# A change to a kernel

A Trainium2 kernel in Tile for eight cores. Each change is traced through the code before it is run; then its result is given, and at the end why.

## The inputs

From the reference program:

~~~python
D_MODEL = 2048
BATCH = 1
SEQ = 256
DEPTH = 2
N_META = 16
ATTN_HEADS = 16
ATTN_HEAD_DIM = 64
ATTN_WIDTH = ATTN_HEADS * ATTN_HEAD_DIM
Q_BLOCK = 128
CONV_WIDTH = D_MODEL - ATTN_WIDTH
CONV_K = 3
PROJ_WIDTH = 3 * ATTN_WIDTH + ATTN_HEADS + 3 * CONV_WIDTH
S5_GROUP = 16
S5_GROUPS = D_MODEL // S5_GROUP
S5_STATE = 64
S5_MIN_DECAY = 1e-4
S5_DT_MIN = 1e-3
S5_DT_MAX = 1e-1
FFN_HIDDEN = int(math.ceil(8 * D_MODEL / 3 / 256) * 256)
NORM_EPS = 1e-6
N_EVEN = (DEPTH + 1) // 2
N_ODD = DEPTH // 2
kernel_name = "fox_shortconv_s5_hybrid_trunk"
~~~

The reference program's inputs, by name, type and shape, before any split over the cores:

~~~text
x: bfloat16 [1, 256, 2048]
meta_tokens: bfloat16 [16, 2048]
norm_g: bfloat16 [2, 4, 2048]
ab_w_in: bfloat16 [1, 2048, 6160]
ab_b_f: bfloat16 [1, 16]
ab_conv_w: bfloat16 [1, 3, 1024]
ab_conv_b: bfloat16 [1, 1024]
ab_w_o: bfloat16 [1, 2048, 2048]
s5_a_re: bfloat16 [1, 128, 64]
s5_a_im: bfloat16 [1, 128, 64]
s5_log_step: bfloat16 [1, 128]
s5_b_re: bfloat16 [1, 128, 64, 16]
s5_b_im: bfloat16 [1, 128, 64, 16]
s5_c_re: bfloat16 [1, 128, 16, 64]
s5_c_im: bfloat16 [1, 128, 16, 64]
s5_d: bfloat16 [1, 2048]
s5_w_glu1: bfloat16 [1, 2048, 2048]
s5_w_glu2: bfloat16 [1, 2048, 2048]
ffn_w_gate: bfloat16 [2, 2048, 5632]
ffn_w_up: bfloat16 [2, 2048, 5632]
ffn_w_down: bfloat16 [2, 5632, 2048]
~~~

## The kernel

This version passes the check below. Parts that the changes do not touch are left out, as marked.

~~~python
import numpy as np
from concourse import mybir, bass
from concourse.masks import make_identity
AF = mybir.ActivationFunctionType
ALU = mybir.AluOpType
AX = mybir.AxisListType
BF = mybir.dt.bfloat16
F32 = mybir.dt.float32
AXES = ("core_a", "core_b", "hbm")
L = 272
LR = 256
NCH = 34
LNEXP = "natural_log_exp_and_others"
EPS = 1e-6
def input_shard_spec():
    ax = AXES
    return {
# ... lines 18 to 21 left out
        "s5_a_re": (None, ax, None),
        "s5_a_im": (None, ax, None),
        "s5_log_step": (None, ax),
# ... lines 25 to 28 left out
        "s5_d": (None, ax),
        "s5_w_glu1": (None, None, ax),
        "s5_w_glu2": (None, None, ax),
        "ffn_w_gate": (None, None, ax),
        "ffn_w_up": (None, None, ax),
# ... lines 34 to 40 stand in the diff
        c[:, 128 + g] = (p // 16 == g)
# ... lines 42 to 47 stand in the diff
    return c, e
def kernel(tc, ins, outs):
    nc = tc.nc
    V, S, P, T, SY = nc.vector, nc.scalar, nc.gpsimd, nc.tensor, nc.sync
    GROUP = [list(range(8))]
    out = outs[0]
    def tt(eng, o, a, b, op):
        return eng.tensor_tensor(out=o, in0=a, in1=b, op=op)
    def mul(eng, o, a, b):
        return tt(eng, o, a, b, ALU.mult)
    def add(eng, o, a, b):
        return tt(eng, o, a, b, ALU.add)
    def sub(eng, o, a, b):
        return tt(eng, o, a, b, ALU.subtract)
    def ts(eng, o, a, s1, op0, s2=None, op1=None):
        if op1 is None:
            return eng.tensor_scalar(out=o, in0=a, scalar1=s1, scalar2=None, op0=op0)
        return eng.tensor_scalar(out=o, in0=a, scalar1=s1, scalar2=s2, op0=op0, op1=op1)
    def stt(o, a, s, b, op0, op1):
        return V.scalar_tensor_tensor(out=o, in0=a, scalar=s, in1=b, op0=op0, op1=op1)
    def act(o, a, f, **kw):
        return S.activation(out=o, in_=a, func=f, **kw)
    import contextlib
    stack = contextlib.ExitStack()
    with stack:
        cp = stack.enter_context(tc.sbuf_pool(name="const", bufs=1))
        wp = stack.enter_context(tc.sbuf_pool(name="wts", bufs=1))
        dp = stack.enter_context(tc.sbuf_pool(name="wdp", bufs=1))
        hp = stack.enter_context(tc.sbuf_pool(name="hp", bufs=1))
        ap_ = stack.enter_context(tc.sbuf_pool(name="acts", bufs=1))
        def big(tag, name, shape, dt=BF):
            return ap_.tile(shape, dt, name=name, tag="big" + tag, bufs=1)
# ... lines 80 to 86 stand in the diff
            return ap_.tile(shape, dt, name=name, tag="c1", bufs=6)
        pp = stack.enter_context(tc.psum_pool(name="ps", bufs=1))
        def acc(name, dt=F32):
            return pp.tile([128, 512], dt, name=name, tag="acc", bufs=6)
# ... lines 91 to 97 stand in the diff
        xj = big("B", "xj", [128, 2, 2048])
        xt = [x01[:, 0, :], x01[:, 1, :], xj[:, 0, :]]
        junk = xj[:, 1, :]
        x = ins["x"][0]
        glt = cp.tile([128, 128], BF, name="glt")
        SY.dma_start(out=xt[2][0:16, :], in_=x[240:256, :])
        SY.dma_start(out=xt[0][0:16, :], in_=ins["meta_tokens"][:, :])
        SY.dma_start(out=xt[0][16:128, :], in_=x[0:112, :])
        SY.dma_start(out=glt[:], in_=ins["norm_g"].rearrange("l n (k p) -> (l n k) p", p=128))
        SY.dma_start(out=xt[1][:, :], in_=x[112:240, :])
        carr, earr = _consts()
        ctab = nc.inline_tensor(carr)
        etab = nc.inline_tensor(earr)
        cst = cp.tile([128, carr.shape[1]], F32, name="cst")
        selst = cp.tile([24, 3, 128], F32, name="selst")
# ... lines 113 to 118 stand in the diff
        colb = {"q": 0, "k": 1024, "v": 2048, "gc": 3072 + 16 + 1024, "xc": 3072 + 16 + 2048, "gb": 3072 + 16}
        slot = {"q": (0, 0), "k": (0, 1), "v": (1, 0), "gc": (1, 1), "xc": (2, 0), "gb": (2, 1)}
        def load_in(n):
# ... lines 122 to 131 stand in the diff
        cwc = cp.tile([128, 4], BF, name="cwc")
        SY.dma_start(out=cwc[:, 0:3], in_=ins["ab_conv_w"][0].rearrange("j c -> c j"))
        SY.dma_start(out=cwc[:, 3:4], in_=ins["ab_conv_b"].rearrange("o c -> c o"))
# ... lines 135 to 149 stand in the diff
            for r in range(2):
                SY.dma_start(out=bw[64 * r:64 * r + 64, ri], in_=bv[r])
        cw_in = cp.tile([128, 2, 2, 64], BF, name="cw_in")
        for ri, n in enumerate(("s5_c_re", "s5_c_im")):
            SY.dma_start(out=cw_in[:, ri], in_=ins[n][0].rearrange("(t g) h p -> (g h) t p", t=2))
        dcol = cp.tile([128, 2], BF, name="dcol")
        SY.dma_start(out=dcol[:], in_=ins["s5_d"][0].rearrange("(t p) -> p t", p=128))
        g13b = cp.tile([128, 256], BF, name="g13b")
        def load_ffn(l):
            wgu = wp.tile([128, 16, 1408], BF, name=f"wgu{l}", tag="wgu")
# ... lines 160 to 181 stand in the diff
        P.tensor_copy(out=identf[:], in_=identb[:])
        onesf = cp.tile([128, 128], F32, name="onesf")
        V.memset(onesf[:], 1.0)
        maskb = cp.tile([128, 128], BF, name="maskb")
        invd = cp.tile([8, 128], F32, name="invd")
# ... lines 187 to 192 left out
            V.memset(e3[:, i, i:i + 1], 1.0)
        epsc = cp.tile([128, 1], F32, name="epsc")
        V.memset(epsc[:], EPS)
        ones1 = f1("ones1", [2, L])
        V.memset(ones1[:], 1.0)
# ... lines 198 to 203 stand in the diff
        act(junk[:], xt[0][:], AF.Square, accum_out=ssx[:, 0:1])
        act(junk[:], xt[1][:], AF.Square, accum_out=ssx[:, 1:2])
# ... lines 206 to 211 stand in the diff
        T.transpose(gps[:, 0:128], glt[:], identb[:])
        V.tensor_copy(out=G[:].rearrange("p a b -> p (a b)"), in_=gps[:, 0:128])
        xg2 = big("B", "xg2", [128, 16, L])
        for kk in range(0, 16, 2):
            tp = pp.tile([128, 2, L], BF, name="tp", tag="acc", bufs=6)
            for j in range(2):
                k = kk + j
                for i, n in ((0, 128), (1, 128), (2, 16)):
                    T.transpose(tp[:, j, i * 128:i * 128 + n], xt[i][:n, k * 128:(k + 1) * 128], identb[:n, :n])
            for j in range(2):
                ts(V, u0[:, kk + j, :], tp[:, j, :], G[:, 0, kk + j:kk + j + 1], ALU.mult)
            S.copy(out=xT[:, kk:kk + 2, :], in_=tp[:])
        def proj(w, c0, m, name):
            ps = acc(name)
            for k in range(16):
                T.matmul(ps[:m, 0:L], lhsT=w[:, k, c0:c0 + m], rhs=u0[:, k, :], start=(k == 0), stop=(k == 15))
            return ps
        def wsl(n):
            i, h = slot[n]
            return w8[i], h * 128
        qT = hb("qT")
        kT = hb("kT")
        vT = hb("vT")
        qps = proj(*wsl("q"), 128, "qps")
        r0p = msc("r0p")
        for i, n in ((0, 128), (1, 128), (2, 16)):
            dg = f1("dg", [128, 128])
            ts(V, dg[:n, :n], identf[:n, 0:n], rcx[:n, i:i + 1], ALU.mult)
            T.matmul(r0p[:, i * 128:i * 128 + n], lhsT=onesf[:n, :], rhs=dg[:n, :n], start=True, stop=True)
# ... lines 241 to 257 stand in the diff
        ts(V, zf[:], zf[:], bfc[:], ALU.add)
        az = f1("az", [2, L])
        act(az[:], zf[:], AF.Abs)
        act(az[:], az[:], AF.Exp, scale=-1.0)
# ... lines 262 to 270 stand in the diff
        mul(V, gg[:, 1, :], Go[:, 5, :], Go[:, 6, :])
        QT = ((0, 128), (128, 128), (256, 16))
        sps = [acc("sps0"), acc("sps1"), acc("sps2a"), acc("sps2b")]
        def sview(qt, hh):
            q0, qn = QT[qt]
            kn = q0 + qn
            return sps[2 + hh][:qn, 0:kn] if qt == 2 else sps[hh][:qn, q0:q0 + kn]
        for qt, (q0, qn) in enumerate(QT):
            kn = q0 + qn
            for hh in range(2):
# ... lines 281 to 301 stand in the diff
        vtok = ap_.tile([128, 3, 128], BF, name="vtok")
        S.copy(out=vtok[:, 0:2, :].rearrange("p a b -> p (a b)"), in_=vtp[:, 0:256])
        S.copy(out=vtok[0:16, 2, :], in_=vtp[0:16, 256:384])
        for pe, sm in pes:
            qn = QT[pes.index((pe, sm))][1]
            kn = sum(QT[pes.index((pe, sm))])
            V.reciprocal(out=sm[:qn], in_=sm[:qn])
            for hh in range(2):
                ts(V, pe[:qn, hh, :kn], pe[:qn, hh, :kn], sm[:qn, hh:hh + 1], ALU.mult)
        pT = ap_.tile([128, 2, 3, L], BF, name="pT", tag="GD", bufs=1)
        for qt, (q0, qn) in enumerate(QT):
            kn = q0 + qn
            pe = pes[qt][0]
            tps = msc("tps", BF)
            tv = tps[:, 0:2 * (qt + 1) * qn].rearrange("p (h b q) -> p h b q", h=2, b=qt + 1)
            for hh in range(2):
                for kb in range(qt + 1):
                    kbn = min(128, kn - kb * 128)
                    T.transpose(tv[:kbn, hh, kb, :], pe[:qn, hh, kb * 128:kb * 128 + kbn], identb[:qn, :qn])
            nb = min(qt + 1, 2)
            V.tensor_copy(out=pT[:, :, 0:nb, q0:kn], in_=tv[:, :, 0:nb, :])
            if qt == 2:
                V.tensor_copy(out=pT[:16, :, 2, q0:kn], in_=tv[:16, :, 2, :])
        oT = hb("oT")
        ops = acc("ops")
        for hh in range(2):
            b0 = 64 * hh
            for kb, (k0, kbn) in enumerate(QT):
                T.matmul(ops[b0:b0 + 64, k0:L], lhsT=vtok[:kbn, kb, b0:b0 + 64], rhs=pT[:kbn, hh, kb, k0:L],
                         start=(kb == 0), stop=(kb == 2), skip_group_check=True)
        gcs = f1("gcs")
        zc = f1("zc", [128, L + 2])
        P.memset(zc[:, 0:2], 0.0)
        cwf = cp.tile([128, 4], F32, name="cwf")
        P.tensor_copy(out=cwf[:], in_=cwc[:])
# ... lines 337 to 342 stand in the diff
        ts(V, cv[:], zc[:, 0:L], cwf[:, 0:1], ALU.mult, cwf[:, 3:4], ALU.add)
        stt(cv[:], zc[:, 1:L + 1], cwf[:, 1:2], cv[:], ALU.mult, ALU.add)
        stt(cv[:], zc[:, 2:L + 2], cwf[:, 2:3], cv[:], ALU.mult, ALU.add)
        mul(V, cv[:], cv[:], r0b[:])
        ps = proj(*wsl("gb"), 128, "gbps")
        cT = hb("cT")
        mul(V, cT[:], ps[:, 0:L], cv[:])
        agA = ap_.tile([128, 16, L], BF, name="agA")
        agM = ap_.tile([128, 8, 2, L], BF, name="agM")
        agH0 = hp.tile([128, 44, L], BF, name="agH0", offset=0)
        agS = [ap_.tile([24, L], F32, name=f"agS{i}") for i in range(5)]
        agF = ap_.tile([128, 8, 2], F32, name="agF")
        def fl3(a):
            return a.rearrange("p a b c -> p a (b c)")
        def rstd_from(ps_ap, n, name, hcopy=None):
            r = f1(name)
            ln = f1("ln")
            act(ln[:, 0:n], ps_ap, AF.Ln, bias=epsc[:])
            if hcopy is not None:
                act(hcopy[:, 0:n], ln[:, 0:n], AF.Exp, scale=-0.5)
            act(r[:, 0:n], ln[:, 0:n], AF.Exp, scale=-0.5)
            return r
        def colsum(srcs, n, name):
            st = pp.tile([1, 512], F32, name=name, tag="ms", bufs=2)
# ... lines 367 to 371 left out
        def bcast_sum(ag, n, name):
            ps = pp.tile([128, 512], F32, name=name, tag="ms", bufs=2)
# ... lines 374 to 377 left out
        def mixer_out(cc, sems, mps, n, base, agm, agsA, agsB, gi, base_u, hown, pre, extra=None):
# ... lines 379 to 384 left out
            i0 = ag_send(cc, agm[:, :, 0, 0:n], mgg[:, 0, 0:n], sems[0], "R p f -> S p R f")
            sb = colsum([msq[:, t, 0:n] for t in range(2)], n, pre + "cs")
            i1 = ag_send(cc, agsA[0:8, 0:n], sb[0:1, 0:n], sems[1], "R p f -> S (R p) f")
            i2 = ag_send(cc, agm[:, :, 1, 0:n], mgg[:, 1, 0:n], sems[2], "R p f -> S p R f")
# ... lines 389 to 411 left out
            i3 = ag_send(cc, agsB[0:8, 0:n], sb2[0:1, 0:n], sems[3], "R p f -> S (R p) f")
# ... lines 413 to 419 left out
        def ffn_hidden(cc, sems, u2, r2, n, wgu, agH, pre, extra=None):
# ... lines 421 to 424 left out
            def finish(t, gp, up):
# ... lines 426 to 436 left out
                if t < 5:
                    dst = agH[:, 8 * t:8 * t + 8, 0:n]
                    incs.append((ag_send(cc, dst, hd[:, 0:n], sems[t], "R p f -> S p R f"), dst))
                else:
                    dst = agH[:, 40:44, 0:n]
                    incs.append((ag_send(cc, dst, hd[:64, 0:n], sems[t], "R (a p) f -> S (R p) a f", a=4), dst))
            head = [(acc(pre + "g"), acc(pre + "u")) for _ in range(2)]
# ... lines 444 to 457 left out
                    for k in KORD:
                        mm(up, 768 + 128 * t, k)
                finish(t, gp, up)
                if extra:
                    extra()
# ... lines 463 to 602 stand in the diff
            def pwh(r, n, h):
                return pw[:, r, 0:n, 4 * h:4 * h + 4].unsqueeze(3).to_broadcast([128, n, 4, 16])
            def vh(a, r, n, h):
                return a[:, r, 4 * h:4 * h + 4].unsqueeze(1).to_broadcast([128, n, 4, 16])
            E = V
            bbp = cp.tile([128, 2, 8, 32], BF, name="bbp")
            for r in range(2):
                ts(E, bbp[:, :, :, 16 * r:16 * r + 16], bb[:], padm[:, r:r + 1], ALU.mult)
            for src, n, dst in ((bb, 8, WT), (CT, 9, GD)):
                for ri in range(2):
                    for h in range(2):
                        hs = slice(4 * h, 4 * h + 4)
                        ta = f2("ta", [128, 9, 4, 16])
                        tb2 = f2("tb2", [128, 9, 4, 16])
                        mul(E, ta[:, 0:n], pwh(0, n, h), vh(src, ri, n, h))
                        mul(E, tb2[:, 0:n], pwh(1, n, h), vh(src, 1 - ri, n, h))
                        if dst is WT:
                            wa, wb = [a[:, 0:n].rearrange("p n q h -> p (n q) h").unsqueeze(2).to_broadcast([128, 32, 2, 16]) for a in (ta, tb2)]
                            tt(E, WT[:, ri, h].rearrange("p n q r h -> p (n q) r h"), wa, wb, ALU.add if ri else ALU.subtract)
                        elif ri == 0:
                            sub(E, dst[:, ri, :, hs, :], ta[:, 0:n], tb2[:, 0:n])
                        else:
                            stt(fl3(dst[:, ri, :, hs, :]), fl3(ta[:, 0:n]), -1.0, fl3(tb2[:, 0:n]), ALU.mult, ALU.subtract)
# ... lines 626 to 633 left out
            for tt_ in range(2):
                for ri in range(2):
                    for dh in range(2):
                        wps = msc("wps", BF)
                        for d in range(4):
                            T.transpose(wps[:, d * 128:(d + 1) * 128], WT[:, ri, tt_, 4 * dh + d].rearrange("p q r h -> p (q r h)"), identb[:])
                        mul(V, WTT[:, tt_, ri, 4 * dh:4 * dh + 4], wps[:, 0:512].rearrange("p (a b) -> p a b", a=4), mw)
                        yield
            KB = ap_.tile([128, 2, 8, 8, 16], BF, name="KB")
            for tt_ in range(2):
                kps = msc("kps2")
                for qq in range(4):
                    q = tt_ * 4 + qq
                    for ri in range(2):
                        T.matmul(kps[32 * qq:32 * qq + 32, 0:128], lhsT=bbp[:, ri, q, :], rhs=GD[:, ri, 0:8, q, :],
                                 start=(ri == 0), stop=(ri == 1), tile_position=(0, 32 * qq))
                kv = kps[:, 0:128].rearrange("p (d h) -> p d h", d=8).unsqueeze(2).to_broadcast([128, 8, 8, 16])
                mv = maskg.unsqueeze(1).unsqueeze(3).to_broadcast([128, 8, 8, 16])
                mul(V, KB[:, tt_], kv, mv)
                k0 = KB[:, tt_, 0].rearrange("p a b -> p (a b)")
                dcf = c1("dcf", [128, 1])
                V.tensor_copy(out=dcf[:], in_=dcol[:, tt_:tt_ + 1])
                stt(k0, identf, dcf[:], k0, ALU.mult, ALU.add)
                yield
            res.extend((CW, WTT, KB))
        outsA = [agA[:], agM[:], agS[0][:], agS[1][:]]
        with tc.collective(replica_groups=GROUP, shared_outs=outsA, sems=6) as cc:
# ... lines 661 to 667 stand in the diff
            def step(n=1):
                for _ in range(n):
                    next(gen, None)
            cc.wait_inc(sm_[1], i1, acquire=[agA[:, 0:8, :]])
            mp = [acc(f"mp{t}") for t in range(2)]
            for k in range(8):
                for t in range(2):
                    T.matmul(mp[t][:, 0:L], lhsT=wo[:, k, 128 * t:128 * t + 128], rhs=agA[:, k, :], start=(k == 0), stop=False)
            cc.wait_inc(sm_[0], i0, acquire=[agA[:, 8:16, :]])
            for t in range(2):
                for k in range(8, 16):
                    T.matmul(mp[t][:, 0:L], lhsT=wo[:, k, 128 * t:128 * t + 128], rhs=agA[:, k, :], start=False, stop=(k == 15))
            def base0(ra, re, t):
                return xg2[:].rearrange("p (r t) f -> p r t f", t=2)[:, ra:re, t, :]
            u2, h1, r2, shh = mixer_out(cc, sm_[2:6], [mp[t][:, 0:L] for t in range(2)], L, None, agM, agS[0], agS[1], 0, base0, xown[:], "a",
                                    lambda: step(2))
        with tc.collective(replica_groups=GROUP, shared_outs=[agH0[:], agS[2][:]], sems=7) as cc:
# ... lines 685 to 687 left out
            for k in range(44):
                for t in range(2):
                    T.matmul(fp[t][:, 0:L], lhsT=wd0[:, k, 128 * t:128 * t + 128], rhs=agH0[:, k, :], start=(k == 0), stop=(k == 43))
                if k % 3 == 2:
                    step()
            for _ in gen:
                pass
            CW, WTT, KB = s5res
            glu = []
# ... lines 697 to 707 stand in the diff
                ts(V, fg[:, t, :], fp[t][:, 0:L], Go[:, 3, t:t + 1], ALU.mult)
                act(fsq[0][:, t, :], fp[t][:, 0:L], AF.Square)
                mul(V, fsq[1][:, t, :], fg[:, t, :], h1[:, t, :])
                act(fsq[2][:, t, :], fp[t][:, 0:L], AF.Square, scale=Go[:, 3, t:t + 1])
            st3 = pp.tile([3, 512], F32, name="st3", tag="ms", bufs=2)
            n_ = 0
            for i in range(3):
                for t in range(2):
                    T.matmul(st3[0:3, 0:L], lhsT=e3[:, i, :], rhs=fsq[i][:, t, :], start=(n_ == 0), stop=(n_ == 5))
                    n_ += 1
            s3 = f1("s3", [3, L])
            V.tensor_copy(out=s3[:], in_=st3[0:3, 0:L])
            i3 = ag_send(cc, agS[2][:], s3[:], sm_[6], "R p f -> S (R p) f")
            cc.wait_inc(sm_[6], i3, acquire=[agS[2][:]])
            sps3 = [acc(f"s3p{i}") for i in range(3)]
            for i in range(3):
                T.matmul(sps3[i][:, 0:L], lhsT=selst[:, i, :], rhs=agS[2][:], start=True, stop=True)
            r5 = rstd_from(sps3[0][:, 0:L], L, "r5")
            s6 = f1("s6")
            mul(V, s6[:], sps3[2][:, 0:L], r5[:])
            stt(s6[:], sps3[1][:, 0:L], 2.0, s6[:], ALU.mult, ALU.add)
            mul(V, s6[:], s6[:], r5[:])
            add(V, s6[:], s6[:], shh[:])
# ... lines 731 to 739 left out
            for t in range(2):
                ts(V, h2g[:, t, :], h2[:, t, 16:], Go[:, 6, t:t + 1], ALU.mult)
# ... lines 742 to 745 left out
        i4 = ag_send(cc, agR[:], h2g[:], cc.sems[5], "R p t f -> S p R t f")
        S.preload_act_table_set("gelu_apprx_tanh_and_others")
# ... lines 748 to 750 left out
        for t_ in range(2):
            for ri in range(2):
                for j in range(8):
                    for qq in range(4):
                        T.matmul(spv[qq][:, ri, t_, :], lhsT=WTT[32 * qq:32 * qq + 32, t_, ri, 7 - j, :],
                                 rhs=u6v[32 * qq:32 * qq + 32, t_, :, j], start=(j == 0), stop=(j == 7), tile_position=(32 * qq, 0))
        yp = [acc(f"yp{t}") for t in range(2)]
        ypv = [yp[t][:, 0:L].rearrange("p (c j) -> p c j", j=8) for t in range(2)]
        for t in range(2):
            for d in range(8):
                T.matmul(ypv[t][:, :, d:8], lhsT=KB[:, t, d].rearrange("p a b -> p (a b)"), rhs=u6v[:, t, :, 0:8 - d],
                         start=(d == 0), stop=False, skip_group_check=True)
        pq = [f2(f"pq{i}", [128, 2, 8, 33]) for i in range(2)]
# ... lines 764 to 770 stand in the diff
        sub(V, vv[:, 1], pq[0][:, 1], pq[1][:, 0])
        zz = f2("zz", [128, 2, 8, 33])
        fl = lambda a: a.rearrange("p a b c -> p (a b c)")
        V.tensor_tensor_scan(out=fl(zz[:]), data0=fl(MD[:]), data1=fl(vv[:]), initial=0.0, op0=ALU.mult, op1=ALU.add)
# ... lines 775 to 782 stand in the diff
            t_, qq = q // 4, q % 4
            for j in range(8):
                for ri in range(2):
                    T.matmul(ypv[t_][32 * qq:32 * qq + 32, :, j], lhsT=CW[:, ri, j, q, :], rhs=xs_[:, ri, q, :],
                             start=False, stop=(q % 4 == 3 and j == 7 and ri == 1), tile_position=(0, 32 * qq), skip_group_check=True)
        gl = f1("gl", [128, 2, LR], BF)
        for t in range(2):
            act(gl[:, t, :], yp[t][:, 16:L], AF.Gelu_apprx_tanh)
        S.preload_act_table_set(LNEXP)
        agG = agA[:, :, 0:LR].rearrange("p (r t) f -> p r t f", t=2)
        sm_ = cc.sems
        i0 = ag_send(cc, agG[:, :, 0, :], gl[:, 0, :], sm_[0], "R p f -> S p R f")
        i5 = ag_send(cc, agG[:, :, 1, :], gl[:, 1, :], sm_[6], "R p f -> S p R f")
        cc.wait_inc(sm_[0], i0, acquire=[agG[:, :, 0, :]])
        zp = [[acc(f"zp{w}{t}") for t in range(2)] for w in range(2)]
        m1 = f2("m1", [128, 2, LR])
        for k in KORD[:8]:
            for t in range(2):
                for w in range(2):
                    T.matmul(zp[w][t][:, 0:LR], lhsT=glu[w][:, k, 128 * t:128 * t + 128], rhs=agA[:, k, 0:LR], start=(k == 0), stop=False)
# ... lines 803 to 815 left out
        u4, h3, r4, _ = mixer_out(cc, sm_[1:5], [m1[:, t, :] for t in range(2)], LR, None, agM, agS[3], agS[4], 1, base1, h2[:, :, 16:], "b")
# ... lines 817 to 859 left out
~~~

## The check

Each version is built for the chip and then run in the instruction-level simulator with its race detector on. The run must end, and the outputs must be finite and agree with the reference within bounds. A version can fail by a data race, a semaphore race, a deadlock, NaN or inf, wrong values, a read of memory that it has not written, or a refusal by the build. The simulator fills memory that was never written with NaN and refuses most reads of bytes that still belong to an earlier tile. Tile gives a tile its slot at its first write; tiles of one tag take their slots in the order in which the code first writes them, while other ready work may be reordered; a deadlock over slots is found when the kernel is built. The race detector takes semaphore waits and drains, with what follows from them, as order. Queue order serves between TensorE's matmuls and transposes, except in the row-tile case below; on another engine it does not order a compute instruction's write after an earlier compute instruction's read, whatever the distance. It also counts as data races, when nothing orders them, two engines on one PSUM bank and 32-partition quadrant, reads included; two matmuls from different row tiles of one tiling mode into one bank and quadrant; and two Pool instructions in which different Q7 cores both read or both write the same 16 partitions, the cores being counted from each operand's start partition. A wait on an engine's compute instruction covers its earlier compute instructions. Most reads of SBUF or PSUM bytes last written under another tensor's name are refused, padding included.

## Change 1, to the kernel above

~~~diff
--- before.py
+++ after.py
@@ -34,7 +34,7 @@
         "ffn_w_down": (None, None, ax),
     }
 def _consts():
-    c = np.zeros((128, 128 + 8 + 2 + 128), np.float32)
+    c = np.zeros((128, 266 + 42), np.float32)
     p = np.arange(128)
     c[:, 0:128] = np.where(p[None, :] <= p[:, None], 0.0, -1e30)
     for g in range(8):
@@ -42,6 +42,8 @@
     for a in range(2):
         c[:, 136 + a] = (p // 64 == a)
     c[:, 138:266] = ((p[:, None] % 32) // 16 == p[None, :] // 64)
+    c[:, 266:275] = np.arange(9)
+    c[:, 275:308] = 8.0 * np.arange(1, 34)
     e = np.zeros((24, 3, 128), np.float32)
     for i in range(3):
         e[i::3, i] = 1.0 / 2048.0
@@ -80,7 +82,7 @@
         def f2(name, shape=None, dt=F32):
             return ap_.tile(shape or [128, 2, L], dt, name=name, tag="f2", bufs=5)
         def f1(name, shape=None, dt=F32):
-            return ap_.tile(shape or [128, L], dt, name=name, tag="f1", bufs=14)
+            return ap_.tile(shape or [128, L], dt, name=name, tag="f1", bufs=13)
         def hb(name, shape=None, dt=BF):
             return ap_.tile(shape or [128, L], dt, name=name, tag="hb", bufs=8)
         def c1(name, shape, dt=F32):
@@ -91,7 +93,20 @@
         def msc(name, dt=F32):
             return pp.tile([128, 512 if dt == F32 else 1024], dt, name=name, tag="ms", bufs=2)
         stack.enter_context(tc.manual_schedule())
+        wj = cp.tile([128, 512], BF, name="wj")
+        def warm(n):
+            ps = msc("warm")
+            for _ in range(n):
+                T.matmul(ps[:, :], lhsT=wj[:, 0:128], rhs=wj[:, :], start=True, stop=True)
+        V.memset(wj[:], 0.0)
         pid = nc.partition_id()
+        chain = []
+        SYNC = mybir.DependencyInfo(mybir.DependencyClass.Sync, mybir.DependencyReason.DATA)
+        def ld(out, in_, w=3):
+            i = SY.dma_start(out=out, in_=in_)
+            if len(chain) >= w:
+                tc.add_manual_dep(i.ins, chain[-w].ins.name, SYNC, reason="bounded loads")
+            chain.append(i)
         x01 = big("A", "x01", [128, 2, 2048])
         xT = big("D", "xT", [128, 16, L])
         u0 = big("C", "u0", [128, 16, L])
@@ -113,6 +128,7 @@
         maskg = cst[:, 128:136]
         padm = cst[:, 136:138]
         maskw = cst[:, 138:266]
+        nvec = cst[:, 266:308]
         wi = ins["ab_w_in"][0].rearrange("(k p) c -> p k c", p=128)
         wfg = cp.tile([128, 16, 2], BF, name="wfg")
         w8 = [dp.tile([128, 16, 256], BF, name=f"win{i}", offset=8192 * i) for i in range(3)]
@@ -122,10 +138,17 @@
             i, h = slot[n]
             SY.dma_start(out=w8[i][:, :, h * 128:(h + 1) * 128], in_=wi[:, :, bass.ds(pid * 128 + colb[n], 128)])
         load_in("q")
-        load_in("k")
         SY.dma_start(out=wfg[:], in_=wi[:, :, bass.ds(pid * 2 + 3072, 2)])
         bfc = cp.tile([2, 1], BF, name="bfc")
         SY.dma_start(out=bfc[:], in_=ins["ab_b_f"].rearrange("o h -> h o"))
+        s5ab = cp.tile([16, 128], BF, name="s5ab")
+        SY.dma_start(out=s5ab[0:8, :], in_=ins["s5_a_re"][0].rearrange("(q r) p -> q (r p)", r=2))
+        SY.dma_start(out=s5ab[8:16, :], in_=ins["s5_a_im"][0].rearrange("(q r) p -> q (r p)", r=2))
+        lsb = cp.tile([128, 8], BF, name="lsb")
+        lsv = ins["s5_log_step"].rearrange("o (q r) -> r o q", r=2)
+        for r in range(2):
+            SY.dma_start(out=lsb[64 * r:64 * r + 64, :], in_=lsv[r].broadcast_to([64, 8]))
+        load_in("k")
         SY.dma_start(out=cst[:], in_=ctab[:, :])
         for n in ("v", "gc", "xc"):
             load_in(n)
@@ -135,15 +158,8 @@
         load_in("gb")
         wo = big("A", "wo", [128, 16, 256])
         wov = ins["ab_w_o"][0].rearrange("(k p) c -> p k c", p=128)
-        for h in (0, 1):
-            SY.dma_start(out=wo[:, 8 * h:8 * h + 8], in_=wov[:, 8 * h:8 * h + 8])
-        s5ab = cp.tile([16, 128], BF, name="s5ab")
-        SY.dma_start(out=s5ab[0:8, :], in_=ins["s5_a_re"][0].rearrange("(q r) p -> q (r p)", r=2))
-        SY.dma_start(out=s5ab[8:16, :], in_=ins["s5_a_im"][0].rearrange("(q r) p -> q (r p)", r=2))
-        lsb = cp.tile([128, 8], BF, name="lsb")
-        lsv = ins["s5_log_step"].rearrange("o (q r) -> r o q", r=2)
-        for r in range(2):
-            SY.dma_start(out=lsb[64 * r:64 * r + 64, :], in_=lsv[r].broadcast_to([64, 8]))
+        for h in range(4):
+            ld(out=wo[:, 4 * h:4 * h + 4], in_=wov[:, 4 * h:4 * h + 4])
         bw = cp.tile([128, 2, 8, 16], BF, name="bw")
         for ri, n in enumerate(("s5_b_re", "s5_b_im")):
             bv = ins[n][0].rearrange("(q r) p h -> r p q h", r=2)
@@ -160,22 +176,22 @@
             gv = ins["ffn_w_gate"][l].rearrange("(k p) c -> p k c", p=128)
             uv = ins["ffn_w_up"][l].rearrange("(k p) c -> p k c", p=128)
             for c0, c1_ in ((0, 256), (256, 512), (512, 704)):
-                for k in range(0, 16, 8):
-                    SY.dma_start(out=wgu[:, k:k + 8, c0:c1_], in_=gv[:, k:k + 8, c0:c1_])
+                for k in range(0, 16, 4):
+                    ld(out=wgu[:, k:k + 4, c0:c1_], in_=gv[:, k:k + 4, c0:c1_])
                     ce = min(c1_, 640)
-                    SY.dma_start(out=wgu[:, k:k + 8, 768 + c0:768 + ce], in_=uv[:, k:k + 8, c0:ce])
-            SY.dma_start(out=wgu[:, :, 704:768], in_=uv[:, :, 640:704])
+                    ld(out=wgu[:, k:k + 4, 768 + c0:768 + ce], in_=uv[:, k:k + 4, c0:ce])
+            ld(out=wgu[:, :, 704:768], in_=uv[:, :, 640:704])
             wd = dp.tile([128, 44, 256], BF, name=f"wd{l}", offset=0)
             dv = ins["ffn_w_down"][l].rearrange("(r c) n -> c r n", r=8)
             for t in range(5):
                 for r in (0, 4):
-                    SY.dma_start(out=wd[:, 8 * t + r:8 * t + r + 4, :], in_=dv[128 * t:128 * t + 128, r:r + 4])
+                    ld(out=wd[:, 8 * t + r:8 * t + r + 4, :], in_=dv[128 * t:128 * t + 128, r:r + 4])
             for r in range(8):
-                SY.dma_start(out=wd[16 * r:16 * r + 16, 40:44, :],
+                ld(out=wd[16 * r:16 * r + 16, 40:44, :],
                              in_=ins["ffn_w_down"][l, 704 * r + 640:704 * r + 704].rearrange("(a p) n -> p a n", a=4))
             return wgu, wd
         wgu0, wd0 = load_ffn(0)
-        SY.dma_start(out=selst[:], in_=etab[:, :, :])
+        ld(out=selst[:], in_=etab[:, :, :])
         identb = cp.tile([128, 128], BF, name="identb")
         make_identity(nc, identb[:])
         identf = cp.tile([128, 128], F32, name="identf")
@@ -198,6 +214,111 @@
         hpi = cp.tile([128, 1], F32, name="hpi")
         V.memset(hpi[:], float(np.pi / 2))
         S.preload_act_table_set(LNEXP)
+        t8 = lambda n: cp.tile([128, 8], F32, name=n)
+        MAGIC = 12582912.0
+        P1, P2 = 6.28125, 0.0019350051879882812
+        P3 = float(2 * np.pi - P1 - P2)
+        def s5_a():
+            abp = msc("abp", BF)
+            T.transpose(abp[:, 0:16], s5ab[:], identb[0:16, 0:16])
+            ab = cp.tile([128, 2, 8], F32, name="ab")
+            S.copy(out=ab[:].rearrange("p a b -> p (a b)"), in_=abp[:, 0:16])
+            lam = t8("lam")
+            ts(P, lam[:], ab[:, 0], -1e-4, ALU.min)
+            dl = t8("dl")
+            act(dl[:], lsb[:], AF.Exp)
+            x1, ang = t8("x1"), t8("ang")
+            mul(P, x1[:], lam[:], dl[:])
+            mul(P, ang[:], ab[:, 1], dl[:])
+            em, po, mk, xs, kq, rg = [t8(n) for n in ("em", "po", "mk", "xs", "kq", "rg")]
+            act(em[:], x1[:], AF.Exp)
+            ts(P, kq[:], ang[:], float(1.0 / (2 * np.pi)), ALU.mult)
+            ts(P, kq[:], kq[:], MAGIC, ALU.add)
+            ts(P, kq[:], kq[:], -MAGIC, ALU.add)
+            for c in (P1, P2, P3):
+                ts(P, rg[:], kq[:], -c, ALU.mult)
+                add(P, ang[:], ang[:], rg[:])
+            ts(P, ang[:], ang[:], 3.1415925, ALU.min, -3.1415925, ALU.max)
+            mn = cp.tile([128, 9, 8], F32, name="mn")
+            mul(P, mn[:], nvec[:, 0:9].unsqueeze(2).to_broadcast([128, 9, 8]), x1[:].unsqueeze(1).to_broadcast([128, 9, 8]))
+            act(mn[:], mn[:], AF.Exp)
+            ts(P, em[:], em[:], -1.0, ALU.add)
+            ts(P, xs[:], x1[:], -0.4, ALU.max)
+            ts(P, po[:], xs[:], 1.0 / 8, ALU.mult, 1.0, ALU.add)
+            for d in (7, 6, 5, 4, 3, 2):
+                mul(P, po[:], po[:], xs[:])
+                ts(P, po[:], po[:], 1.0 / d, ALU.mult, 1.0, ALU.add)
+            mul(P, po[:], po[:], xs[:])
+            ts(P, mk[:], x1[:], -0.35, ALU.is_ge)
+            sub(P, po[:], po[:], em[:])
+            mul(P, po[:], po[:], mk[:])
+            add(P, em[:], em[:], po[:])
+            return ab, lam, em, ang, mn
+        def s5_t(ab, lam, em, ang, mn):
+            at = cp.tile([128, 42, 8], F32, name="at")
+            kt = f2("kt", [128, 42, 8])
+            mul(V, at[:], nvec.unsqueeze(2).to_broadcast([128, 42, 8]), ang[:].unsqueeze(1).to_broadcast([128, 42, 8]))
+            ts(V, kt[:], at[:], float(1.0 / (2 * np.pi)), ALU.mult)
+            ts(V, kt[:], kt[:], MAGIC, ALU.add)
+            ts(V, kt[:], kt[:], -MAGIC, ALU.add)
+            f3 = lambda a: a[:].rearrange("p a b -> p (a b)")
+            for c in (P1, P2, P3):
+                stt(f3(at), f3(kt), -c, f3(at), ALU.mult, ALU.add)
+            ts(V, at[:], at[:], 3.1415925, ALU.min, -3.1415925, ALU.max)
+            tab = cp.tile([128, 2, 42, 8], F32, name="tab")
+            sh = t8("sh")
+            S.preload_act_table_set("silu_and_others")
+            act(tab[:, 1], at[:], AF.Sin)
+            act(sh[:], at[:, 1], AF.Sin, scale=0.5)
+            act(at[:], at[:], AF.Abs)
+            act(tab[:, 0], at[:], AF.Sin, scale=-1.0, bias=hpi[:])
+            S.preload_act_table_set(LNEXP)
+            return ab, lam, em, mn, tab, sh
+        def s5_small(ab, lam, em, mn, tab, sh):
+            pw = cp.tile([128, 2, 9, 8], F32, name="pw")
+            for r in range(2):
+                mul(V, pw[:, r], mn[:], tab[:, r, 0:9])
+            cm1, nr, den, t1, cr, ci, dn2 = [t8(n) for n in ("cm1", "nr", "den", "t1", "cr", "ci", "dn2")]
+            ni = pw[:, 1, 1]
+            stt(cm1[:], sh[:], -2.0, sh[:], ALU.mult, ALU.mult)
+            mul(V, nr[:], em[:], tab[:, 0, 1])
+            mul(V, den[:], lam[:], lam[:])
+            mul(V, t1[:], ab[:, 1], ab[:, 1])
+            add(V, nr[:], nr[:], cm1[:])
+            add(V, den[:], den[:], t1[:])
+            mul(V, cr[:], nr[:], lam[:])
+            mul(V, t1[:], ni, ab[:, 1])
+            V.reciprocal(out=dn2[:], in_=den[:])
+            mul(V, ci[:], ni, lam[:])
+            add(V, cr[:], cr[:], t1[:])
+            mul(V, t1[:], nr[:], ab[:, 1])
+            mul(V, cr[:], cr[:], dn2[:])
+            sub(V, ci[:], ci[:], t1[:])
+            mul(V, ci[:], ci[:], dn2[:])
+            bb = cp.tile([128, 2, 8, 16], F32, name="bb")
+            tb = cp.tile([128, 2, 8, 16], F32, name="tb")
+            crb = cr[:].unsqueeze(2).to_broadcast([128, 8, 16])
+            cib = ci[:].unsqueeze(2).to_broadcast([128, 8, 16])
+            mul(V, bb[:, 0], bw[:, 0], crb)
+            mul(V, tb[:, 0], bw[:, 1], cib)
+            mul(V, bb[:, 1], bw[:, 1], crb)
+            sub(V, bb[:, 0], bb[:, 0], tb[:, 0])
+            mul(V, tb[:, 1], bw[:, 0], cib)
+            add(V, bb[:, 1], bb[:, 1], tb[:, 1])
+            MD = cp.tile([128, 2, 8, 33], F32, name="MD")
+            V.tensor_copy(out=MD[:], in_=mn[:, 8].unsqueeze(1).unsqueeze(3).to_broadcast([128, 2, 8, 33]))
+            V.memset(MD[:, :, :, 0:1], 0.0)
+            CT = cp.tile([128, 2, 8, 16], F32, name="CT")
+            cps = msc("cps", BF)
+            for ri in range(2):
+                for tt_ in range(2):
+                    T.transpose(cps[0:64, (ri * 2 + tt_) * 128:(ri * 2 + tt_ + 1) * 128], cw_in[:, ri, tt_, :], identb[:])
+            cpv = cps[0:64, 0:512].rearrange("p (a q r h) -> p a q r h", a=2, q=8, r=2)
+            for r in range(2):
+                for ri in range(2):
+                    S.copy(out=CT[64 * r:64 * r + 64, ri], in_=cpv[:, ri, :, r, :])
+            RT = [tab[:, r, 9:42, :].rearrange("p c q -> p q c") for r in range(2)]
+            return bb, pw, CT, RT, MD
         ssx = cp.tile([128, 3], F32, name="ssx")
         V.memset(ssx[:], 1.0)
         act(junk[:16], xt[2][:16], AF.Square, accum_out=ssx[:16, 2:3])
@@ -206,6 +327,7 @@
         rcx = cp.tile([128, 3], F32, name="rcx")
         act(rcx[:], ssx[:], AF.Ln, scale=1.0 / 2048.0, bias=epsc[:])
         act(rcx[:], rcx[:], AF.Exp, scale=-0.5)
+        warm(14)
         G = cp.tile([128, 8, 16], F32, name="G")
         Go = cp.tile([128, 8, 2], F32, name="Go")
         gps = msc("gps", BF)
@@ -241,17 +363,21 @@
         r0b = f1("r0b")
         V.tensor_copy(out=r0b[:], in_=r0p[:, 0:L])
         stt(qT[:], qps[:, 0:L], 0.125, r0b[:], ALU.mult, ALU.mult)
-        V.tensor_copy(out=Go[:], in_=G[:, :, bass.ds(pid * 2, 2)])
         r0s = f1("r0s")
         mul(P, r0s[:], r0b[:], r0b[:])
-        for k in range(16):
-            ts(P, xg2[:, k, :], xT[:, k, :], G[:, 2, k:k + 1], ALU.mult)
-        ps = proj(*wsl("k"), 128, "kps")
-        mul(V, kT[:], ps[:, 0:L], r0b[:])
-        V.tensor_copy(out=maskb[:], in_=cst[:, 0:128])
-        sel = cp.tile([2, 2, 128], F32, name="sel")
+        sel = cp.tile([66, 2, 128], BF, name="sel")
+        negc3 = hb("negc3", [66, L])
+        P.memset(negc3[:], 0.0)
+        P.memset(sel[:], 0.0)
         for h in range(2):
-            V.tensor_copy(out=sel[:, h, :], in_=identf[0:2, h:h + 1].to_broadcast([2, 128]))
+            for b in (0, 32, 64):
+                P.tensor_copy(out=sel[b:b + 2, h, :], in_=identf[b:b + 2, b + h:b + h + 1].to_broadcast([2, 128]))
+        def xg(eng, k0, k1):
+            for k in range(k0, k1):
+                if eng is S:
+                    act(xg2[:, k, :], xT[:, k, :], AF.Copy, scale=G[:, 2, k:k + 1])
+                else:
+                    ts(V, xg2[:, k, :], xT[:, k, :], G[:, 2, k:k + 1], ALU.mult)
         fps = proj(wfg, 0, 2, "fps")
         zf = f1("zf", [2, L])
         mul(V, zf[:], fps[0:2, 0:L], r0b[0:2, :])
@@ -262,9 +388,25 @@
         act(az[:], az[:], AF.Ln, bias=1.0)
         mnz = f1("mnz", [2, L])
         ts(V, mnz[:], zf[:], 0.0, ALU.min)
+        xg(V, 0, 3)
         sub(V, mnz[:], az[:], mnz[:])
         negc = f1("negc", [2, L])
         V.tensor_tensor_scan(out=negc[:], data0=ones1[:], data1=mnz[:], initial=0.0, op0=ALU.mult, op1=ALU.add)
+        nmid = hb("nmid", [2, L])
+        V.tensor_copy(out=negc3[0:2, :], in_=negc[:])
+        sub(V, mnz[:], negc[:], negc3[0:2, :])
+        V.tensor_copy(out=nmid[:], in_=mnz[:])
+        S.copy(out=negc3[32:34, :], in_=nmid[:])
+        sub(V, negc3[64:66, :], mnz[:], nmid[:])
+        s5a = s5_a()
+        xg(S, 10, 16)
+        ps = proj(*wsl("k"), 128, "kps")
+        mul(V, kT[:], ps[:, 0:L], r0b[:])
+        V.tensor_copy(out=maskb[:], in_=cst[:, 0:128])
+        V.tensor_copy(out=Go[:], in_=G[:, :, bass.ds(pid * 2, 2)])
+        xg(V, 3, 10)
+        vps = proj(*wsl("v"), 128, "vps")
+        mul(V, vT[:], vps[:, 0:L], r0b[:])
         xown = f1("xown", [128, 2, L], BF)
         gg = cp.tile([128, 2, 2], F32, name="gg")
         mul(V, gg[:, 0, :], Go[:, 1, :], Go[:, 2, :])
@@ -281,21 +423,19 @@
                 b0 = 64 * hh
                 sv = sview(qt, hh)
                 T.matmul(sv, lhsT=qT[b0:b0 + 64, q0:kn], rhs=kT[b0:b0 + 64, 0:kn], start=True, stop=False)
-                T.matmul(sv, lhsT=sel[:, hh, 0:qn], rhs=negc[:, 0:kn], start=False, stop=False)
+                T.matmul(sv, lhsT=sel[:, hh, 0:qn], rhs=negc3[:, 0:kn], start=False, stop=False)
                 T.matmul(sv[:, q0:kn], lhsT=identb[:qn, :qn], rhs=maskb[:qn, :qn], start=False, stop=True)
-        vps = proj(*wsl("v"), 128, "vps")
         pes = []
         for qt, (q0, qn) in enumerate(QT):
             kn = q0 + qn
             nm = c1("nm", [128, 2])
             sm = c1("sm", [128, 2])
-            pe = ap_.tile([128, 2, L], BF, name=f"pe{qt}", tag="f1", bufs=14)
+            pe = ap_.tile([128, 2, L], BF, name=f"pe{qt}", tag="f1", bufs=13)
             for hh in range(2):
                 V.tensor_reduce(out=nm[:qn, hh:hh + 1], in_=sview(qt, hh), axis=AX.X, op=ALU.max, negate=True)
             for hh in range(2):
                 act(pe[:qn, hh, :kn], sview(qt, hh), AF.Exp, bias=nm[:qn, hh:hh + 1], accum_out=sm[:qn, hh:hh + 1])
             pes.append((pe, sm))
-        mul(V, vT[:], vps[:, 0:L], r0b[:])
         vtp = msc("vtp", BF)
         for i, n in ((0, 128), (1, 128), (2, 16)):
             T.transpose(vtp[:n, i * 128:(i + 1) * 128], vT[:, i * 128:i * 128 + n], identb[:])
@@ -337,6 +477,7 @@
         ps = proj(*wsl("gc"), 128, "gcps")
         V.tensor_copy(out=oT[:], in_=ops[:, 0:L])
         mul(V, gcs[:], ps[:, 0:L], r0s[:])
+        s5t = s5_t(*s5a)
         ps = proj(*wsl("xc"), 128, "xcps")
         mul(V, zc[:, 2:], ps[:, 0:L], gcs[:])
         cv = f1("cv")
@@ -463,140 +604,6 @@
             S.preload_act_table_set(LNEXP)
             for t, (i, d) in enumerate(incs):
                 cc.wait_inc(sems[t], i, acquire=[d])
-        def s5_small():
-            t = lambda n: cp.tile([128, 8], F32, name=n)
-            abp = msc("abp", BF)
-            T.transpose(abp[:, 0:16], s5ab[:], identb[0:16, 0:16])
-            ab = cp.tile([128, 2, 8], F32, name="ab")
-            V.tensor_copy(out=ab[:].rearrange("p a b -> p (a b)"), in_=abp[:, 0:16])
-            lam = t("lam")
-            ts(V, lam[:], ab[:, 0], -1e-4, ALU.min)
-            dl = t("dl")
-            act(dl[:], lsb[:], AF.Exp)
-            x1, ang = t("x1"), t("ang")
-            mul(V, x1[:], lam[:], dl[:])
-            mul(V, ang[:], ab[:, 1], dl[:])
-            em, po, mk = t("em"), t("po"), t("mk")
-            act(em[:], x1[:], AF.Exp)
-            ts(V, em[:], em[:], -1.0, ALU.add)
-            xs = t("xs")
-            ts(V, xs[:], x1[:], -0.4, ALU.max)
-            ts(V, po[:], xs[:], 1.0 / 8, ALU.mult, 1.0, ALU.add)
-            for d in (7, 6, 5, 4, 3, 2):
-                mul(V, po[:], po[:], xs[:])
-                ts(V, po[:], po[:], 1.0 / d, ALU.mult, 1.0, ALU.add)
-            mul(V, po[:], po[:], xs[:])
-            ts(V, mk[:], x1[:], -0.35, ALU.is_ge)
-            sub(V, po[:], po[:], em[:])
-            mul(V, po[:], po[:], mk[:])
-            add(V, em[:], em[:], po[:])
-            mag = t("mag")
-            ts(V, mag[:], em[:], 1.0, ALU.add)
-            kq = t("kq")
-            rg = t("rg")
-            MAGIC = 12582912.0
-            ts(V, kq[:], ang[:], float(1.0 / (2 * np.pi)), ALU.mult)
-            ts(V, kq[:], kq[:], MAGIC, ALU.add)
-            ts(V, kq[:], kq[:], -MAGIC, ALU.add)
-            p1, p2 = 6.28125, 0.0019350051879882812
-            p3 = float(2 * np.pi - p1 - p2)
-            for c in (p1, p2, p3):
-                ts(V, rg[:], kq[:], -c, ALU.mult)
-                add(V, ang[:], ang[:], rg[:])
-            ts(V, ang[:], ang[:], 3.1415925, ALU.min, -3.1415925, ALU.max)
-            sn, cs, sh = t("sn"), t("cs"), t("sh")
-            S.preload_act_table_set("silu_and_others")
-            act(sn[:], ang[:], AF.Sin)
-            act(sh[:], ang[:], AF.Sin, scale=0.5)
-            act(cs[:], ang[:], AF.Abs)
-            act(cs[:], cs[:], AF.Sin, scale=-1.0, bias=hpi[:])
-            S.preload_act_table_set(LNEXP)
-            cm1 = t("cm1")
-            mul(V, cm1[:], sh[:], sh[:])
-            ts(V, cm1[:], cm1[:], -2.0, ALU.mult)
-            nr, ni = t("nr"), t("ni")
-            mul(V, nr[:], em[:], cs[:])
-            add(V, nr[:], nr[:], cm1[:])
-            mul(V, ni[:], mag[:], sn[:])
-            den, t1 = t("den"), t("t1")
-            mul(V, den[:], lam[:], lam[:])
-            mul(V, t1[:], ab[:, 1], ab[:, 1])
-            add(V, den[:], den[:], t1[:])
-            V.reciprocal(out=den[:], in_=den[:])
-            cr, ci = t("cr"), t("ci")
-            mul(V, cr[:], nr[:], lam[:])
-            mul(V, t1[:], ni[:], ab[:, 1])
-            add(V, cr[:], cr[:], t1[:])
-            mul(V, cr[:], cr[:], den[:])
-            mul(V, ci[:], ni[:], lam[:])
-            mul(V, t1[:], nr[:], ab[:, 1])
-            sub(V, ci[:], ci[:], t1[:])
-            mul(V, ci[:], ci[:], den[:])
-            bb = cp.tile([128, 2, 8, 16], F32, name="bb")
-            tb = cp.tile([128, 8, 16], F32, name="tb")
-            crb = cr[:].unsqueeze(2).to_broadcast([128, 8, 16])
-            cib = ci[:].unsqueeze(2).to_broadcast([128, 8, 16])
-            mul(V, bb[:, 0], bw[:, 0], crb)
-            mul(V, tb[:], bw[:, 1], cib)
-            sub(V, bb[:, 0], bb[:, 0], tb[:])
-            mul(V, bb[:, 1], bw[:, 1], crb)
-            mul(V, tb[:], bw[:, 0], cib)
-            add(V, bb[:, 1], bb[:, 1], tb[:])
-            pw = cp.tile([128, 2, 9, 8], F32, name="pw")
-            V.memset(pw[:, 0, 0], 1.0)
-            V.memset(pw[:, 1, 0], 0.0)
-            mul(V, pw[:, 0, 1], mag[:], cs[:])
-            V.tensor_copy(out=pw[:, 1, 1], in_=ni[:])
-            tq = cp.tile([128, 16, 8], F32, name="tq")
-            def cmul(o, a, b, n, tmp):
-                mul(V, o[0], a[0], b[0])
-                mul(V, tmp, a[1], b[1])
-                sub(V, o[0], o[0], tmp)
-                mul(V, o[1], a[0], b[1])
-                mul(V, tmp, a[1], b[0])
-                add(V, o[1], o[1], tmp)
-            n = 1
-            while n < 8:
-                bsc = [pw[:, r, n:n + 1].to_broadcast([128, n, 8]) for r in range(2)]
-                cmul([pw[:, r, n + 1:2 * n + 1] for r in range(2)], [pw[:, r, 1:n + 1] for r in range(2)], bsc, n, tq[:, 0:n])
-                n *= 2
-            m8 = t("m8")
-            mul(V, m8[:], mag[:], mag[:])
-            mul(V, m8[:], m8[:], m8[:])
-            mul(V, m8[:], m8[:], m8[:])
-            u8 = cp.tile([128, 2, 8], F32, name="u8")
-            u8b = cp.tile([128, 2, 8], F32, name="u8b")
-            V.tensor_copy(out=u8[:, 0], in_=cs[:])
-            V.tensor_copy(out=u8[:, 1], in_=sn[:])
-            cur, oth = u8, u8b
-            for _ in range(3):
-                cmul([oth[:, r] for r in range(2)], [cur[:, r] for r in range(2)], [cur[:, r] for r in range(2)], 1, tq[:, 0])
-                cur, oth = oth, cur
-            RT = cp.tile([128, 2, 8, NCH], F32, name="RT")
-            V.memset(RT[:, 0, :, 0:1], 1.0)
-            V.memset(RT[:, 1, :, 0:1], 0.0)
-            for r in range(2):
-                V.tensor_copy(out=RT[:, r, :, 1:2], in_=cur[:, r].unsqueeze(2))
-            tr = cp.tile([128, 8, 16], F32, name="tr")
-            n = 1
-            while n < 33:
-                e = min(n, 33 - n)
-                bsc = [RT[:, r, :, n:n + 1].to_broadcast([128, 8, e]) for r in range(2)]
-                cmul([RT[:, r, :, n + 1:n + 1 + e] for r in range(2)], [RT[:, r, :, 1:1 + e] for r in range(2)], bsc, e, tr[:, :, 0:e])
-                n += e
-            MD = cp.tile([128, 2, 8, 33], F32, name="MD")
-            V.tensor_copy(out=MD[:], in_=m8[:].unsqueeze(1).unsqueeze(3).to_broadcast([128, 2, 8, 33]))
-            V.memset(MD[:, :, :, 0:1], 0.0)
-            CT = cp.tile([128, 2, 8, 16], F32, name="CT")
-            cps = msc("cps", BF)
-            for ri in range(2):
-                for tt_ in range(2):
-                    T.transpose(cps[0:64, (ri * 2 + tt_) * 128:(ri * 2 + tt_ + 1) * 128], cw_in[:, ri, tt_, :], identb[:])
-            cpv = cps[0:64, 0:512].rearrange("p (a q r h) -> p a q r h", a=2, q=8, r=2)
-            for r in range(2):
-                for ri in range(2):
-                    V.tensor_copy(out=CT[64 * r:64 * r + 64, ri], in_=cpv[:, ri, :, r, :])
-            return bb, pw, CT, RT, MD
         def s5_big(bb, pw, CT, res):
             WT = big("D", "WT", [128, 2, 2, 8, 4, 2, 16])
             GD = ap_.tile([128, 2, 9, 8, 16], BF, name="GD", tag="GD", bufs=1)
@@ -661,7 +668,7 @@
             sm_ = cc.sems
             i1 = ag_send(cc, agA[:, 0:8, :], oT[:], sm_[1], "R p f -> S p R f")
             i0 = ag_send(cc, agA[:, 8:16, :], cT[:], sm_[0], "R p f -> S p R f")
-            bb, pw, CT, RT, MD = s5_small()
+            bb, pw, CT, RT, MD = s5_small(*s5t)
             V.tensor_copy(out=xown[:], in_=xT[:, bass.ds(pid * 2, 2), :])
             s5res = []
             gen = s5_big(bb, pw, CT, s5res)
@@ -697,11 +704,11 @@
             for n in ("s5_w_glu1", "s5_w_glu2"):
                 w = hp.tile([128, 16, 256], BF, name=n, offset=8192 * len(glu))
                 gv = ins[n][0].rearrange("(k p) c -> p k c", p=128)
-                for h in range(2):
-                    SY.dma_start(out=w[:, 8 * h:8 * h + 8], in_=gv[:, 8 * h:8 * h + 8])
+                for h in range(4):
+                    ld(out=w[:, 4 * h:4 * h + 4], in_=gv[:, 4 * h:4 * h + 4])
                 glu.append(w)
             wgu1, wd1 = load_ffn(1)
-            SY.dma_start(out=g13b[:], in_=ins["norm_g"][1, 3:4, bass.ds(pid * 256, 256)].broadcast_to([128, 256]))
+            ld(out=g13b[:], in_=ins["norm_g"][1, 3:4, bass.ds(pid * 256, 256)].broadcast_to([128, 256]))
             fg = f2("fg")
             fsq = [f1(f"fsq{i}", [128, 2, L], BF) for i in range(3)]
             for t in range(2):
@@ -764,7 +771,7 @@
         vv = f2("vv", [128, 2, 8, 33])
         for qq in range(4):
             for r in range(2):
-                rv = RT[:, r, :, 1:34].rearrange("p (t q) c -> p q t c", q=4)[:, qq].unsqueeze(1).to_broadcast([128, 2, 2, 33])
+                rv = RT[r].rearrange("p (t q) c -> p q t c", q=4)[:, qq].unsqueeze(1).to_broadcast([128, 2, 2, 33])
                 ov = pq[r][:].rearrange("p r (t q) c -> p q r t c", q=4)[:, qq]
                 mul(V, ov, spv[qq][:, :, :, 0:33], rv)
         add(V, vv[:, 0], pq[0][:, 0], pq[1][:, 1])
@@ -775,8 +782,8 @@
         xs_ = f1("xs_", [128, 2, 8, NCH], BF)
         V.memset(xs_[:, :, :, 0:1], 0.0)
         for ri in range(2):
-            mul(V, pq[0][:, ri], zz[:, ri], RT[:, 0, :, 1:34])
-            mul(V, pq[1][:, ri], zz[:, ri], RT[:, 1, :, 1:34])
+            mul(V, pq[0][:, ri], zz[:, ri], RT[0])
+            mul(V, pq[1][:, ri], zz[:, ri], RT[1])
         sub(V, xs_[:, 0, :, 1:34], pq[0][:, 0], pq[1][:, 1])
         add(V, xs_[:, 1, :, 1:34], pq[0][:, 1], pq[1][:, 0])
         for q in range(8):
~~~

### Trace

1. The hunks, in order.
 - `_consts`: widened to 308 columns, with multiples 0..8 in 266:275 and 8..264 in 275:308.
 - `f1`, and `pe`, which shares its tag: 14 slots become 13.
 - New `wj`, `warm` (PSUM tag `ms`), `ld` with a manual edge, and `nvec`.
 - Loads: `s5ab`, `lsb` and `load_in("k")` move; `wo`, FFN, `selst`, GLU and `g13b` loads go through `ld`, and the wo, gate, up and GLU loads are also cut finer.
 - `s5_small` is split into `s5_a` (Pool and Scalar), `s5_t` (sine tables) and `s5_small`.
 - `warm(14)` goes in before `gps`.
 - `sel` becomes [66,2,128] bf16. `negc3` and `nmid` are new `hb` tiles, and the `xg2` scaling is spread over Vector and Scalar.
 - The score matmul uses `negc3`; the v projection moves earlier.
 - `RT` becomes a view of `tab`.

2. Constants. `c[:, 275:308] = 8.0 * np.arange(1, 34)` is 33 values into 33 columns. `nvec = cst[:, 266:308]` is 42 wide. `tab[:, r, 9:42, :]` has 33 entries, the powers that the old `RT[:, r, :, 1:34]` held. The shapes agree at each use.

3. `ld`. Trips 0 to 2 add no edge. Trip 3 depends on `chain[-3]`, trip 0. Each edge points to an earlier DMA on the same queue, so the edges alone form no cycle. `wo` must wait for `x01` to be released by the transposes; their inputs were issued earlier on SP. No cycle shows.

4. `warm`. `wj` is cleared by `V.memset(wj[:], 0.0)`, and the output is [128,512] fp32, exactly one 2 KiB bank. Each of the 14 matmuls starts its own group and nothing reads the result. `warm`, `gps`, `r0p`, `abp` rotate over two `ms` slots: `abp` needs `gps` released, and the copy into `G` precedes it. Closed.

5. Does `f1` run short with 13 slots? In the printed front part, the tiles live around the conv are `r0b`, `r0s`, three `pe`, `zc`, `gcs` and `cv`, eight in all. `xown` takes its slot only at its later first write. In the third stretch, three `fsq`, `s3`, `ln`, `r5` and `s6` are seven, plus what `mixer_out` holds, whose lines are left out. No shortage is shown.

6. `hb` with eight slots: `qT`, `kT`, `vT`, `negc3`, `nmid`, `oT`, `cT` are seven. Space: const grows by about 2 KB (`wj` 1024, `tab` 2688, `at` 1344, `mn` 288, `tb` 512, `cst` 168, less `RT` 2176, `tr`, `tq`, `sel` and small tiles), and `f1` gives back about 1.1 KB. The total cannot be formed, because several tiles are left out.

7. Values of the decay row. `sel[b + h, h, :]` is 1 from `identf[b:b+2, b+h:b+h+1]`, for b = 0, 32, 64. High part in rows 0:2, middle in 32:34, low in 64:66. All other rows of both operands are zeroed by the two memsets. The 66-row product therefore sums three bf16 parts, about 24 bits, and NaN cannot enter. The two inputs of `sub(V, negc3[64:66, :], mnz[:], nmid[:])` both start at partition 0, so the quadrant hazard of two-input Vector instructions is absent.

8. Row tiles in the score banks. For hh=1 the q/k matmul uses rows 64:128, the 66-row one spans the whole array, and the mask uses 128 or 16 rows. Within a bank these are not two row tiles of one tiling mode, and each hh has its own bank. No conflict.

9. Sine tables. The largest multiple is 264, and the reduced angle at most about 3.1416, so `kt` stays near 132 and `kt * 6.28125` is exact. The clamp to ±3.1415925 precedes `Sin`. `sh` is read from `at[:, 1]` before the in-place `Abs`. `pw[n]` is exp(n·x1) times cos and sin of n·ang, as the old recurrence made; `cm1` is (-2·sh)·sh; `MD` takes `mn[:, 8]`. Values agree.

10. Pool neighbours of the new copies: `P.memset(negc3[:], 0.0)`, `P.memset(sel[:], 0.0)`, then `P.tensor_copy(out=sel[b:b + 2, h, :], in_=identf[b:b + 2, ...])` for h = 0, 1 and b = 0, 32, 64. The check counts cores from each operand's start partition. At b=32 the operands start at 32, so Q7 core 0 reads and writes the group 32–47. The memset starts at 0, so there core 2 writes 32–47. Is memset before copy ordered? The two overlap in bytes of `sel`, a dependency Tile tracks and must wait on; that wait covers earlier Pool work such as `r0s`. The six copies all use core 0, so they agree with each other.

11. What follows the copies on Pool? The next printed Pool instruction is `ts(P, lam[:], ab[:, 0], -1e-4, ALU.min)` over 128 partitions from 0: core 2 reads and writes 32–47, core 4 64–79. Against the copy at h=1, b=32 two different cores both read and both write 32–47, and at b=64 the same holds for 64–79. The Trainium skill's GPSIMD page states that consecutive Pool instructions are no barrier between Q7 cores, so queue order does not help.

12. Does some wait order `lam` after the copies?
 - `lam` shares no bytes with `sel` or `identf`. Its input comes from `S.copy(out=ab...)`, which follows `T.transpose(abp...)`, which needs `s5ab`, `identb` and the `ms` slot freed by the Vector copy into `G`.
 - Scalar and Vector wait on Pool for `negc3`, but only for its memset, which is earlier than the copies.
 - The first printed reader of `sel` outside Pool is the score matmul, after all of `s5_a`.
 - `mul(P, x1[:], lam[:], dl[:])` may wait on `lam`, but that comes after the pair.
 So no printed dependency orders the pair. Only an automatic guard in Tile for Q7 core mappings would, and its byte dependencies give none.

13. Other places. `act(..., AF.Copy, scale=G[...])` takes a per-partition scale, which ACTIVATE accepts. `CT` is copied out of PSUM by Scalar, which may read it. `xg2` is complete before its later readers.

14. Weighing. Values, shapes and printed slots close. The one fault that stays open is step 11: the partition-shifted Pool copies of `sel` beside the full-width `lam`, with no wait between. The forecast is a data race. The doubt is whether Tile adds a Pool wait by itself.

Verdict before the run: it fails with a data race (chance of passing: 39 in 100).

### Result

The version passed the check.

## Why change 1 passed

A near version was refused by the build:

~~~text
ValueError: Not enough space for pool "acts" with 96.65625 kb per partition, max_allocated=0 in MemoryType.SB. There was 95.71875 kb per partition left
Pool allocated at kernel.py:94
~~~

From that version to this one:

~~~diff
--- before.py
+++ after.py
@@ -83,5 +83,5 @@
             return ap_.tile(shape or [128, 2, L], dt, name=name, tag="f2", bufs=5)
         def f1(name, shape=None, dt=F32):
-            return ap_.tile(shape or [128, L], dt, name=name, tag="f1", bufs=14)
+            return ap_.tile(shape or [128, L], dt, name=name, tag="f1", bufs=13)
         def hb(name, shape=None, dt=BF):
             return ap_.tile(shape or [128, L], dt, name=name, tag="hb", bufs=8)
@@ -367,5 +367,5 @@
         mul(P, r0s[:], r0b[:], r0b[:])
         sel = cp.tile([66, 2, 128], BF, name="sel")
-        negc3 = ap_.tile([66, L], BF, name="negc3")
+        negc3 = hb("negc3", [66, L])
         P.memset(negc3[:], 0.0)
         P.memset(sel[:], 0.0)
@@ -431,5 +431,5 @@
             nm = c1("nm", [128, 2])
             sm = c1("sm", [128, 2])
-            pe = ap_.tile([128, 2, L], BF, name=f"pe{qt}", tag="f1", bufs=14)
+            pe = ap_.tile([128, 2, L], BF, name=f"pe{qt}", tag="f1", bufs=13)
             for hh in range(2):
                 V.tensor_reduce(out=nm[:qn, hh:hh + 1], in_=sview(qt, hh), axis=AX.X, op=ALU.max, negate=True)
~~~

The most delicate printed place is space. The near version needed 96.65625 KB of "acts" where 95.71875 KB was left: 0.9375 KB, or 960 bytes, too much. A pool must fit what the others leave; the message states that rule. Two things differ. `f1` goes from 14 slots to 13, and its largest printed tile, `zc` [128, 274] fp32, takes 1096 bytes. `negc3` moves from its own 544 bytes to an existing `hb` slot. The first saving alone covers 960, the second alone does not (not run separately); together they give at least 1640. The `pe` line keeps the same count for the shared tag.

The smaller tag also had to avoid a slot deadlock. In printed first-write order `ones1`, three `dg`, `r0b`, `r0s`, `zf`, `az`, `mnz`, `negc` and three `pe` fill 13; `zc` comes next and can take the slot of `ones1`, whose last reader is the earlier `negc` scan. In `hb`, seven of eight slots are named.

The Pool copies into `sel[b:b + 2, h, :]` beside `lam` were not reported. No printed dependency orders them, so likely Tile orders such Pool instructions itself; no run shows the wait, and this pass settles nothing about the chip there.

The trace in hindsight. Steps 12 and 14 went wrong. Step 11 correctly recognised different Q7 cores on one group of partitions for `P.tensor_copy(out=sel[b:b + 2, h, :], ...)` and `ts(P, lam[:], ab[:, 0], -1e-4, ALU.min)`. Step 12 then took the lack of shared bytes as lack of any order: "Only an automatic guard in Tile ... would, and its byte dependencies give none." That guard was assumed absent without evidence, although Tile is described as producing all semaphores. The printed code does not show whether the guard exists, so the doubt in step 14 deserved more weight than the forecast.

Step 5 listed what is live around the conv, but did not walk first writes in order; that walk, with `ones1` released before `zc`, closes the 13-slot risk for the printed front part up to `zc`. Step 6's sums hold: const grows by about 2 KB and `f1` returns about 1.1 KB. It also rightly counted `negc3` among the eight `hb` slots, where it adds no bytes; the near version spent 544 on a slot of its own.

To carry over. When a change grows one SBUF pool and cuts a slot from a tag in another, add the bytes and walk that tag's first writes through every reused slot. For partition-shifted Pool copies, missing byte overlap alone does not show that Tile leaves the pair unordered.
